# A change to a kernel

A Trainium2 kernel in raw Bass. Each change is traced through the code before it is run; then its result is given, and at the end why.

## The inputs

From the reference program:

~~~python
D_MODEL = 1024
BATCH = 1
SEQ = 512
DEPTH = 1
DEC_BATCH = 1
DEC_SEQ = 1024
PAST_LEN = 128
N_MEM = 256
GRID_W = 64
HEAD_DIM = 64
D_MIX = D_MODEL
D_SGU = D_MIX // 2
SGU_HEADS = D_SGU // HEAD_DIM
D_NA = D_MIX - D_SGU
NA_HEADS = D_NA // HEAD_DIM
D_IN = 2 * D_SGU + 3 * D_NA
CHUNK = 128
NA_KH_MAX = 8
NA_KW = 16
NA_QCOLS = 16
NA_KCOLS = 2 * NA_KW
N_COL_BLOCKS = GRID_W // NA_QCOLS
XA_HEADS = 4
XA_HEAD_DIM = 128
D_XA = XA_HEADS * XA_HEAD_DIM
N_GROUPS = 4
EXPERTS_PER_GROUP = 8
N_EXPERTS = N_GROUPS * EXPERTS_PER_GROUP
TOP_K_IN_GROUP = 2
D_EXPERT = 128
EPS = 1e-6
kernel_name = 'hymba_gmlp_natten_hmoe_encoder'
_drawn_inputs = setup_inputs
def setup_inputs(seed: int = 0) -> dict:
    key = jax.random.key(seed)
    ks = jax.random.split(key, 32)
    nrm = lambda k, shape, s: jax.random.normal(k, shape, jnp.float32) * s
    gain = lambda k, shape: 1.0 + 0.02 * jax.random.normal(k, shape, jnp.float32)
    L = DEPTH
    return {
        'x_prompt': nrm(ks[0], (BATCH, SEQ, D_MODEL), 1.0),
        'x_sample': nrm(ks[1], (DEC_BATCH, DEC_SEQ, D_MODEL), 1.0),
        'mem_prompt': nrm(ks[2], (BATCH, N_MEM, D_MODEL), 1.0),
        'mem_sample': nrm(ks[3], (DEC_BATCH, N_MEM, D_MODEL), 1.0),
        'g_mix': gain(ks[4], (L, D_MODEL)),
        'w_in': nrm(ks[5], (L, D_MODEL, D_IN), D_MODEL ** -0.5),
        'g_sgu_v': gain(ks[6], (L, D_SGU)),
        'sgu_w': nrm(ks[7], (L, SGU_HEADS, CHUNK, CHUNK), CHUNK ** -0.5),
        'sgu_b': 1.0 + nrm(ks[8], (L, SGU_HEADS, CHUNK), 0.02),
        'na_rpb': nrm(ks[9], (L, NA_HEADS, 2 * NA_KH_MAX - 1, 2 * NA_KW - 1), 0.1),
        'g_out_a': gain(ks[10], (L, D_SGU)),
        'g_out_b': gain(ks[11], (L, D_NA)),
        'w_out': nrm(ks[12], (L, D_MIX, D_MODEL), D_MIX ** -0.5),
        'g_xattn': gain(ks[13], (L, D_MODEL)),
        'g_mem': gain(ks[14], (L, D_MODEL)),
        'w_xq': nrm(ks[15], (L, D_MODEL, D_XA), D_MODEL ** -0.5),
        'w_xkv': nrm(ks[16], (L, D_MODEL, 2 * D_XA), D_MODEL ** -0.5),
        'w_xo': nrm(ks[17], (L, D_XA, D_MODEL), D_XA ** -0.5),
        'g_moe': gain(ks[18], (L, D_MODEL)),
        'w_router_group': nrm(ks[19], (L, D_MODEL, N_GROUPS), D_MODEL ** -0.5),
        'w_router_expert': nrm(ks[20], (L, D_MODEL, N_EXPERTS), D_MODEL ** -0.5),
        'w_exp_gate': nrm(ks[21], (L, N_EXPERTS, D_MODEL, D_EXPERT), D_MODEL ** -0.5),
        'w_exp_up': nrm(ks[22], (L, N_EXPERTS, D_MODEL, D_EXPERT), D_MODEL ** -0.5),
        'w_exp_down': nrm(ks[23], (L, N_EXPERTS, D_EXPERT, D_MODEL), D_EXPERT ** -0.5),
        'g_final': gain(ks[24], (D_MODEL,)),
    }
def setup_inputs(seed=0):
    import zlib
    import numpy as np
    out = dict(_drawn_inputs(seed))
    spreads = {}
    factors = {'g_sgu_v': 3.302,
     'sgu_b': 3.382,
     'g_out_a': 2.897,
     'g_out_b': 2.825,
     'g_xattn': 8.0,
     'g_mem': 5.429,
     'g_final': 8.114,
     'g_moe': 8.0}
    for name, (base, spread) in spreads.items():
        noise = np.random.default_rng([zlib.crc32(name.encode()), seed]).standard_normal(out[name].shape)
        drawn = base * np.exp(spread * noise) if base else spread * noise
        out[name] = __import__('jax').numpy.asarray(drawn.astype(out[name].dtype))
    for name, factor in factors.items():
        out[name] = (out[name] * factor).astype(out[name].dtype)
    return out
~~~

## The kernel

This version passes the check below. Parts that the changes do not touch are left out, as marked.

~~~python
import concourse.bass as bass
from concourse import mybir
from contextlib import ExitStack
F32 = mybir.dt.float32
F32R = mybir.dt.float32r
I32 = mybir.dt.int32
ALU = mybir.AluOpType
ACT = mybir.ActivationFunctionType
AX = mybir.AxisListType.X
P = 128
D = 1024
KT = D // P
SEQ_P, SEQ_S = 512, 1024
T = SEQ_P + SEQ_S
NT = T // P
CH = 512
NCH = T // CH
N_MEM = 256
HALF = 512
NH = 8
HD = 64
NPAIR = NH // 2
GW = 64
KC = 32
# ... lines 25 to 28 left out
KREL = 12
XH = 4
# ... lines 31 to 34 left out
MASKED = -1.0e30
NA_SCALE = HD ** -0.5
XA_SCALE = P ** -0.5
NA_GROUPS = [((0, 1), 4, False), ((0, 1), 0, False),
# ... lines 39 to 44 left out
def hymba_encoder(nc, a, y_prompt, y_sample):
    ctx = ExitStack()
    with ctx:
        def sem(name):
            return ctx.enter_context(nc.semaphore(name))
        def pair(name):
            return [sem(f"{name}_{j}") for j in range(2)]
        used = [0]
        def at(kb, *shape, dt=F32):
            used[0] += 1
            base = nc.sbuf_base + (-nc.sbuf_base) % 32
            return nc.alloc_sbuf_tensor_at(f"at_{kb}_{used[0]}".replace(".", "_"), [P, *shape], dt, offset=base + int(kb * 1024))[:]
        bank = [ctx.enter_context(nc.psum_tensor(f"bank{i}", [P, 512], F32)) for i in range(8)]
        def dram(name, shape, dt=F32):
            return nc.dram_tensor(name, shape, dt, kind="Internal").ap()
        y_mix = dram("y_mix", [T, 2 * HALF])
        v_att = dram("v_att", [T, HALF])
        rpb_pad = dram("rpb_pad", [NH * 15, 96])
        xn_moe = dram("xn_moe", [T, D])
        slot_tok = dram("slot_tok", [NBLK * P, 1], I32)
        y_exp = dram("y_exp", [NBLK * P, D])
        ident = at(192, P)
# ... lines 67 to 71 left out
        ms = small[:, 64:96]
        ms_eps = small[:, 96:128]
        rs = small[:, 128:160]
        na_st = small[:, 160:192]
        xa_st = small[:, 192:224]
# ... lines 77 to 88 stand in the diff
        na_bias = at(96, NPAIR, 3, KREL, KC)
        na_bias_row = at(114, NPAIR, 3, KREL, KC)
        w_qk = [at(132 + 4 * j, KT, P) for j in range(2)]
        w_qk_hi = [at(kb, KT, P, dt=F32R) for kb in (140, 194)]
        w_qk_lo = [at(132 + 4 * j, KT, P, dt=F32R) for j in range(2)]
        xT_hi = at(0, KT, T, dt=F32R)
        xT_lo = at(48, KT, T, dt=F32R)
        bias_src = at(200, 3, 15, KC)
        pad_t = at(206, 96)
        qk = at(144, NH, T)
        vals = at(0, NKG * 4, HALF)
# ... lines 100 to 103 left out
        H = at(0, NT, D)
        w_out = [at(48 + 16 * n, KT, HALF) for n in range(2)]
        w_out_hi = [at(kb, KT, HALF, dt=F32R) for kb in (80, 128)]
        w_out_lo = [at(48 + 16 * n, KT, HALF, dt=F32R) for n in range(2)]
        y_cat = [at(96 + 4 * j, D) for j in range(2)]
        x_res = [at(104 + 4 * j, D) for j in range(2)]
        y_T = [at(112 + 4 * j, KT, P) for j in range(2)]
        y_hi = [at(176 + 4 * j, KT, P, dt=F32R) for j in range(2)]
        y_lo = [at(112 + 4 * j, KT, P, dt=F32R) for j in range(2)]
        yb_junk = at(198, HALF)
        mem_in = [at(120 + 4 * j, D) for j in range(2)]
        w_xkv = at(144, KT, D)
        mem_T = at(176, KT, 4 * P)
        k_mem = at(128, XH, 4 * P)
        v_mem = at(136, 4, HALF)
        hs = [at(194 + 4 * j, D) for j in range(2)]
        w_xq = at(80, KT, HALF)
        w_xo = at(144, XH, D)
        h_T = at(176, KT, CH)
# ... lines 123 to 126 left out
        r_T = [at(168 + 4 * j, KT, P) for j in range(2)]
        w_rt = at(202, KT, NG + NE)
# ... lines 129 to 148 left out
        before = at(182.5, P)
# ... lines 150 to 155 left out
        w_gu = [at(kb, 2, KT, FE) for kb in slots_kb]
        w_dn = [at(kb + 8, D) for kb in slots_kb]
        x_g = [at(144 + 4 * j, D) for j in range(2)]
        x_gT = [at(152 + 4 * j, KT, P) for j in range(2)]
# ... lines 160 to 162 left out
        y_st = [at(164 + 4 * j, D) for j in range(2)]
        y_g = [[at(144 + 8 * j + 4 * n, D) for n in range(2)] for j in range(2)]
        out_st = [at(160 + 4 * j, D) for j in range(2)]
        gf_row = at(172, D)
        blk = ctx.enter_context(nc.Block())
        w_in_here = [sem(f"w_in_here_{n}") for n in range(3)]
        consts_here = sem("consts_here")
        sgu_w_here = sem("sgu_w_here")
        x_here = pair("x_here")
        w_qk_here = pair("w_qk_here")
        pad_here, bias_here = sem("pad_here"), sem("bias_here")
        vals_here = [sem(f"vals_here_{n}") for n in range(NKG // 2)]
        v_stored, ya_stored = pair("v_stored"), pair("ya_stored")
        na_stored = pair("na_stored")
# ... lines 177 to 183 stand in the diff
                             "mix_bias", "ya_mul", "ya_sq", "ya_eps", "ya_rs", "yan_ready"))
        att_done, att_copied = sem("att_done"), sem("att_copied")
        qk_done, qk_evac_v, qk_evac_s = pair("qk_done"), pair("qk_evac_v"), pair("qk_evac_s")
        hi_made, lo_made = sem("hi_made"), sem("lo_made")
# ... lines 188 to 192 left out
        y_here, xr_here = pair("y_here"), pair("xr_here")
        yb_ready, yt_done = pair("yb_ready"), pair("yt_done")
        yT_evac, wo_done, h_added = sem("yT_evac"), sem("wo_done"), pair("h_added")
        mem_here = pair("mem_here")
        n_sq, n_eps, n_rs, n_ready, nt_done, nt_evac = (sem(n) for n in ("n_sq", "n_eps", "n_rs", "n_ready", "nt_done", "nt_evac"))
        xn_stored = pair("xn_stored")
# ... lines 199 to 206 left out
        xg_here = pair("xg_here")
        xgt_done, xgt_evac, gu_done, e_silu, e_act, et_done, et_evac, y_done, y_evac_s, y_evac_v = (
            sem(n) for n in ("xgt_done", "xgt_evac", "gu_done", "e_silu", "e_act", "et_done", "et_evac", "y_done", "y_evac_s", "y_evac_v"))
        y_sent, all_sent, unused_filled = pair("y_sent"), sem("all_sent"), sem("unused_filled")
        f_add, f_out = sem("f_add"), sem("f_out")
        yg_here, out_sent = pair("yg_here"), pair("out_sent")
# ... lines 213 to 223 left out
        for c in range(NCH):
            nxt = []
            if c + 1 < NCH:
                stages += [("T", norms.index(("h", TPC * (c + 1) + n))) for n in range(TPC)]
                nxt = [("q", c + 1, h) for h in range(XH)]
            stages += [("S", 8 * c + s) for s in range(4)]
            for s in range(8):
                if s < len(nxt):
                    stages.append(("mm", len(groups)))
                    groups.append(nxt[s])
# ... lines 234 to 272 left out
        def expert_blocks(eng, body):
            rounds = NE // RING
            for n in range(RING):
                body(n, n // 2, n, 0, False)
            with eng.Fori(1, rounds - 1) as r:
                for n in range(RING):
                    body(RING * r + n, RING // 2 * r + n // 2, n, r, False)
            for n in range(RING):
                r = rounds - 1
                body(RING * r + n, RING // 2 * r + n // 2, n, r, n == RING - 1)
        def overflow_blocks(eng, body):
            used = eng.value_load(over_n[0:1, 0:1], min_val=0, max_val=NOVER)
            with eng.Fori(0, NOVER // 4) as i:
                for n in range(4):
                    with eng.If(used > 4 * i + n):
                        body(NE + 4 * i + n, NE // 2 + 2 * i + n // 2, n, NE // RING + i)
# ... lines 289 to 302 stand in the diff
            dve.wait_ge(hi_made, place + 1)
            nc.vector.tensor_tensor(lo, x, hi.bitcast(F32), ALU.subtract).then_inc(lo_made, 1)
        def split_products(out, terms):
            for k, (w_hi, w_lo, x_hi, x_lo) in enumerate(terms):
                nc.tensor.matmul(out, w_hi, x_hi, start=(k == 0), stop=False)
                nc.tensor.matmul(out, w_lo, x_hi, start=False, stop=False)
                last = nc.tensor.matmul(out, w_hi, x_lo, start=False, stop=(k == len(terms) - 1))
            return last
        def first_then_loop(eng, n, body):
            body(0)
            with eng.Fori(1, n) as i:
                body(i)
        def tiles(eng, body, pairs=NT // 2):
            for j in range(2):
                body(0, j, False)
            with eng.Fori(1, pairs - 1) as i:
                for j in range(2):
# ... lines 320 to 325 stand in the diff
            def column(name):
                return a[name][0].rearrange("(k p) -> p k", p=P)
            sp.dma_start(sgu_nat, a["sgu_w"][0].rearrange("h p q -> p h q")).then_inc(sgu_w_here, 16)
            sp.dma_start(g_mix, column("g_mix"), allow_slow_non_contiguous=True).then_inc(consts_here, 16)
# ... lines 330 to 336 left out
            sp.dma_start(w_uvv[1], w_in[:, :, HALF:2 * HALF]).then_inc(w_in_here[1], 16)
            sp.dma_start(w_uvv[0], w_in[:, :, 0:HALF]).then_inc(w_in_here[0], 16)
            sp.dma_start(w_uvv[2], w_in[:, :, 4 * HALF:5 * HALF]).then_inc(w_in_here[2], 16)
            rpb = a["na_rpb"][0]
            sp.wait_ge(fill_made, 1)
            sp.dma_start(pad_t[0:NH * 15, 39:55], rpb.rearrange("h r c -> (h r) c")[:, 7:23]).then_inc(pad_here, 16)
            sp.wait_ge(pad_here, 16)
            sp.dma_start(rpb_pad, pad_t[0:NH * 15, :]).then_inc(pad_here, 16)
            sp.wait_ge(pad_here, 32)
            sp.wait_ge(fill_made, 2)
            pad = rpb_pad.rearrange("(h r) c -> h r c", r=15)
            spread = 0
            for qc in range(QC):
                dst = bias_src[qc:P:QC]
                for kind in range(3):
# ... lines 352 to 354 left out
                    elif kind == 2 and qc > 8:
                        d, s = dst[:, 2, :, QC:KC], rpb[:, :, 15 - qc:31 - qc]
                    else:
                        d, s = dst[:, kind], pad[:, :, start:start + KC]
# ... lines 359 to 378 stand in the diff
            for j in range(2):
                sp.wait_ge(v_stored[j], 16 * NT // 2)
                sp.wait_ge(qk_done[j], NH // 2)
            for g in range(NKG):
# ... lines 383 to 385 left out
            for n in range(2):
                cols = a["w_out"][0][:, n * HALF:(n + 1) * HALF]
                sp.dma_start(w_out[n], cols.rearrange("(k p) n -> p k n", p=P)).then_inc(w_out_here, 16)
            def head_pair(hp):
                for g in range(NKG):
                    sp.wait_ge(o_evac, 4 * (NKG * hp + g + 1))
                    for half in range(2):
                        dst = y_mix[g * GTOK:(g + 1) * GTOK, bass.ds(HALF + (2 * hp + half) * HD, HD)]
                        sp.dma_start(dst.rearrange("(n q) d -> q n d", n=4),
                                     na_o[g % 2][half * HD:(half + 1) * HD]).then_inc(na_stored[g % 2], 16)
            first_then_loop(sp, NPAIR, head_pair)
# ... lines 397 to 399 left out
            def load_rows(i, j, x_rows):
                sp.wait_ge(yt_done[j], i)
                sp.dma_start(y_cat[j], y_mix[bass.ds((2 * i + j) * P, P)]).then_inc(y_here[j], 16)
# ... lines 403 to 415 left out
            with sp.Fori(2, NT // 2) as i:
                for j in range(2):
                    load_rows(i, j, a["x_sample"][0][bass.ds(i * GTOK - SEQ_P, GTOK)])
# ... lines 419 to 423 left out
            def load_expert(e, n, used):
                if used is not None:
                    sp.wait_ge(y_done, used)
                one = slice(e, e + 1) if isinstance(e, int) else bass.ds(e, 1)
# ... lines 428 to 435 left out
            for n in range(first_moe, len(norms)):
# ... lines 437 to 439 left out
                if t == TPC - 1:
                    sp.wait_ge(mm_done, n_groups["q", NCH - 1, XH - 1] + 1)
# ... lines 442 to 445 left out
            with sp.Fori(0, NE // RING - 1) as r:
# ... lines 447 to 449 left out
            def load_overflow(b, half, n, r):
                e = sp.value_load(over_e[0:1, bass.ds(b - NE, 1)], min_val=0, max_val=NE - 1)
# ... lines 452 to 465 left out
        def _(pool):
            xp, xsm = a["x_prompt"][0], a["x_sample"][0]
            for j in range(2):
                pool.dma_start(x_in[j], xp[j * P:(j + 1) * P]).then_inc(x_here[j], 16)
            pool.memset(neg_half, -0.5).then_inc(const_made, 1)
            pool.memset(eps, EPS).then_inc(const_made, 1)
            pool.memset(ident, 0.0).then_inc(ident_made, 1)
            pool.wait_ge(ident_made, 1)
            pool.affine_select(out=ident, in_=ident, compare_op=ALU.not_equal, fill=1.0, base=0,
                               pattern=[[-1, P]], channel_multiplier=1).then_inc(ident_made, 1)
            pool.wait_ge(const_made, 2)
            def rsqrt(col, squares, n_sq, eps_sem, n_eps, out_sem):
                pool.wait_ge(squares, n_sq)
                pool.tensor_tensor(ms_eps[:, col:col + 1], ms[:, col:col + 1], eps, ALU.add).then_inc(eps_sem, 1)
# ... lines 480 to 486 stand in the diff
            def tile_work(i, j, last, next_rows):
                t = 2 * i + j
                if j == 0:
# ... lines 490 to 500 left out
            pool.tensor_scalar(bias_src, bias_src, -1.0, 0.0, ALU.mult, ALU.add).then_inc(bias_neg, 1)
            with pool.Fori(1, NT // 2 - 1) as i:
                for j in range(2):
# ... lines 504 to 509 stand in the diff
                pool.memset(q_diag[j], 0.0).then_inc(diag_zero, 1)
            pool.wait_ge(diag_zero, 2)
            for j in range(2):
                pool.wait_ge(qk_evac_v[j], 2 * (NH // 2))
                pool.wait_ge(qk_evac_s[j], NH // 2)
# ... lines 515 to 521 left out
            first_then_loop(pool, NPAIR, head_pair)
            def rsqrt_pair(i, j):
                n = i + 1 + NT // 2
                rsqrt(j, x_sq[j], n, x_eps[j], n, x_rs[j])
            tiles(pool, lambda i, j, last: rsqrt_pair(i, j))
            for n in range(len(norms)):
                rsqrt(4 + n % 2, n_sq, n + 1, n_eps, n + 1, n_rs)
            pool.wait_ge(mm_done, n_groups["q", NCH - 1, XH - 1] + 1)
# ... lines 530 to 544 left out
            for k in range(2):
                for t in range(NT):
                    pool.indirect_dma_start(out=slot_tok, out_offset=bass.IndirectOffsetOnAxis(ap=slot[:, k, t:t + 1], axis=0),
# ... lines 548 to 553 left out
            def gather(rows, j):
                pool.indirect_dma_start(out=x_g[j], out_offset=None, in_=xn_moe,
                                        in_offset=bass.IndirectOffsetOnAxis(ap=rows, axis=0)).then_inc(xg_here[j], 16)
# ... lines 557 to 566 left out
            def gather_y(t):
                if t >= 2:
                    pool.wait_ge(f_add, 2 * (t - 1))
                for k in range(2):
                    pool.indirect_dma_start(out=y_g[t % 2][k], out_offset=None, in_=y_exp,
                                            in_offset=bass.IndirectOffsetOnAxis(ap=slot[:, k, t:t + 1], axis=0)).then_inc(yg_here[t % 2], 16)
# ... lines 573 to 575 left out
                    gather_y(t + 1)
                n = len(norms) + t
                rsqrt(4 + n % 2, n_sq, n + 1, n_eps, n + 1, n_rs)
        @blk.scalar
# ... lines 580 to 594 stand in the diff
                if not last:
                    square_x(*nxt)
                act.wait_ge(v_done, t + 1)
                act.wait_ge(vn_ready, t)
                nc.scalar.activation(v_g, bank[2][:], ACT.Gelu_apprx_tanh).then_inc(v_gelu, 1)
                act.wait_ge(v_gelu, t + 1)
                act.wait_ge(ya_sq, t)
                nc.scalar.activation(sq_junk, v_g, ACT.Square, scale=HALF ** -0.5,
                                     accum_out=ms[:, 2:3]).then_inc(v_sq, 1)
                act.wait_ge(u_done, t + 1)
# ... lines 605 to 611 stand in the diff
                act.wait_ge(att_copied, t + 1)
                act.dma_start(v_att[bass.ds(t * P, P)], v_st[j]).then_inc(v_stored[j], 16)
                act.wait_ge(ya_mul, t + 1)
                act.wait_ge(v_sq, t + 1)
                nc.scalar.activation(sq_junk, y_a, ACT.Square, scale=HALF ** -0.5,
                                     accum_out=ms[:, 3:4]).then_inc(ya_sq, 1)
                act.wait_ge(yan_ready, t + 1)
                for r in range(2):
                    dst = y_mix[bass.ds(i * GTOK, GTOK), 0:HALF].rearrange("(n r c) d -> n r c d", n=4, r=QROWS)
                    act.dma_start(dst[:, 2 * j + r], y_an[j][r * GW:(r + 1) * GW]).then_inc(ya_stored[j], 16)
            tiles(act, tile_work)
# ... lines 623 to 625 left out
            def split_w(i, j):
                act.wait_ge(w_qk_here[j], 16 * (i + 1))
                act.wait_ge(qk_done[j], i)
                make_hi(act, split_w_qk(i, j), w_qk_hi[j], w_qk[j])
            act.wait_ge(att_done, NT)
# ... lines 631 to 638 stand in the diff
                    nc.scalar.activation(qk[:, 2 * i + j, CH:2 * CH], bank[3 * j + 1][:], ACT.Copy).then_inc(qk_evac_s[j], 1)
                    if not last:
                        split_w(i + 1, j)
            channel_tiles(0)
            with act.Fori(1, NH // 2 - 1) as i:
                channel_tiles(i)
            channel_tiles(NH // 2 - 1, True)
            def head_pair(hp):
                base = NSTEP * hp
                def exps(s):
                    width = len(NA_GROUPS[s // 2][0]) * P
                    act.wait_ge(s_min, base + s + 1)
                    for n in range(2):
                        p = na_p[s % 2][:, n, 0:width]
                        nc.scalar.activation(p, p, ACT.Exp, bias=na_st[:, 2 * (s % 2) + n:2 * (s % 2) + n + 1], scale=-1.0,
                                             accum_out=na_st[:, 4 + 2 * (s % 2) + n:5 + 2 * (s % 2) + n]).then_inc(p_exp, 1)
                def evac_pT(s):
# ... lines 656 to 658 left out
                    nc.scalar.activation(na_pT[s % 2][:, 0, 0:width], bank[4][:, 0:width], ACT.Copy).then_inc(pt_evac_s, 1)
# ... lines 660 to 666 left out
            make_hi(act, split_w_out(0), w_out_hi[0], w_out[0])
            with act.Fori(1, NPAIR) as hp:
                head_pair(hp)
            def square_y(i, j):
                act.wait_ge(y_here[j], 16 * (i + 1))
                act.wait_ge(x_sq[1 - j], NT // 2 + i + j)
                nc.scalar.activation(yb_junk, y_cat[j][:, HALF:], ACT.Square, scale=HALF ** -0.5,
                                     accum_out=ms[:, j:j + 1]).then_inc(x_sq[j], 1)
            def split_y_tile(i, j):
                t = 2 * i + j
                act.wait_ge(yT_evac, 2 * (t + 1))
                make_hi(act, split_y(t), y_hi[j], y_T[j])
            square_y(0, 0)
# ... lines 680 to 691 stand in the diff
            def wait_source(eng, n):
                kind, t = norms[n]
                if kind == "mem":
                    eng.wait_ge(mem_here[n % 2], 16 * (n // 2 + 1))
                elif kind == "h":
                    eng.wait_ge(h_added[t % 2], 2 * (t // 2 + 1))
                else:
                    eng.wait_ge(mm_evac, n_groups["xo", t, 1] + 1)
            act.wait_ge(x_sq[1], NT)
            for what, n in order:
                if what == "pre":
# ... lines 703 to 708 left out
                    nc.scalar.activation(hs[n % 2], source(n), ACT.Square, scale=D ** -0.5,
                                         accum_out=ms[:, 4 + n % 2:5 + n % 2]).then_inc(n_sq, 1)
                elif what == "S":
# ... lines 712 to 714 left out
                    for h in range(2):
                        k = 2 * (n % 4) + h
                        nc.scalar.activation(p_x[n % 4][:, h], bank[6 + n % 2][:, h * N_MEM:(h + 1) * N_MEM], ACT.Exp,
                                             bias=xa_st[:, 8 + k:9 + k], scale=XA_SCALE,
                                             accum_out=xa_st[:, 16 + k:17 + k]).then_inc(px_exp, 1)
                elif what == "PT":
# ... lines 721 to 724 left out
                    nc.scalar.activation(pT_x[:, 2 * hp:2 * hp + 2, :, t * P:(t + 1) * P],
                                         bank[2 + n % 2][:].rearrange("p (h m t) -> p h m t", h=2, m=2), ACT.Copy).then_inc(ptx_evac, 1)
# ... lines 727 to 730 left out
            def expert(b, half, n, r, last=False):
# ... lines 732 to 735 left out
                nc.scalar.activation(y_st[n % 2][:, 0:HALF], bank[5][:], ACT.Copy).then_inc(y_evac_s, 1)
                act.wait_ge(y_evac_s, b + 1)
                act.wait_ge(y_evac_v, b + 1)
                act.dma_start(y_exp[bass.ds(b * P, P)], y_st[n % 2]).then_inc(y_sent[n % 2], 16)
# ... lines 740 to 746 left out
            nc.scalar.activation(xa_st[:, 0:1], xa_st[:, 0:1], ACT.Copy).then_inc(all_sent, 1)
            for t in range(NT):
# ... lines 749 to 751 left out
                n = len(norms) + t
                nc.scalar.activation(out_st[t % 2], H[:, t], ACT.Square, scale=D ** -0.5,
                                     accum_out=ms[:, 4 + n % 2:5 + n % 2]).then_inc(n_sq, 1)
        @blk.vector
# ... lines 756 to 762 stand in the diff
                nc.vector.tensor_copy(sgu_wT[:, 4 * n:4 * n + 4], bank[n][:].rearrange("p (h q) -> p h q", h=4)).then_inc(sgu_evac, 1)
# ... lines 764 to 780 stand in the diff
                if not last:
                    scale_x(*nxt)
                dve.wait_ge(v_rs, t + 1)
                dve.wait_ge(mix_done, t)
                nc.vector.scalar_tensor_tensor(v_n, v_g, rs[:, 2:3], gv_row, ALU.mult, ALU.mult).then_inc(vn_ready, 1)
                if not last:
                    evac_xT(*nxt)
                dve.wait_ge(mix_done, t + 1)
                dve.wait_ge(ya_mul, t)
                nc.vector.tensor_tensor(mixed.rearrange("p (h d) -> p h d", h=NH), bank[5][:].rearrange("p (h d) -> p h d", h=NH),
                                        sgu_b.unsqueeze(2).to_broadcast([P, NH, HD]), ALU.add).then_inc(mix_bias, 1)
# ... lines 792 to 794 left out
                nc.vector.tensor_tensor(y_a, mixed, u_g, ALU.mult).then_inc(ya_mul, 1)
                dve.wait_ge(ya_rs, t + 1)
                dve.wait_ge(ya_stored[j], 32 * i)
                nc.vector.tensor_scalar(y_an[j], y_a, rs[:, 3:4], None, ALU.mult).then_inc(yan_ready, 1)
            tiles(dve, tile_work)
            for j in range(2):
                dve.wait_ge(ya_stored[j], 16 * 2 * NT // 2)
                dve.wait_ge(v_stored[j], 16 * NT // 2)
            def split_w(i, j):
                make_lo(dve, split_w_qk(i, j), w_qk_lo[j], w_qk[j], w_qk_hi[j])
# ... lines 805 to 812 stand in the diff
                    for n in (0, 2):
                        nc.vector.tensor_copy(qk[:, 2 * i + j, n * CH:(n + 1) * CH], bank[3 * j + n][:]).then_inc(qk_evac_v[j], 1)
                    if not last:
                        split_w(i + 1, j)
            channel_tiles(0)
            with dve.Fori(1, NH // 2 - 1) as i:
                channel_tiles(i)
            channel_tiles(NH // 2 - 1, True)
            dve.wait_ge(bias_here, 16 * 3 * QC + 16 * 2 * NH * QROWS)
            def head_pair(hp):
                base = NSTEP * hp
                def scores(s):
                    keys, first, row_masked = NA_GROUPS[s // 2]
                    width = len(keys) * P
                    kind = s % 2
                    bias = (na_bias_row if row_masked else na_bias)[:, hp, kind:kind + 2, first:first + width // KC]
                    for n in range(2):
# ... lines 830 to 832 left out
                        nc.vector.scalar_tensor_tensor(
                            na_p[s % 2][:, n, 0:width].rearrange("p (r c) -> p r c", c=KC),
                            bank[2 * (s % 2) + n][:, 0:width].rearrange("p (r c) -> p r c", c=KC), -NA_SCALE,
                            bias[:, n], ALU.mult, ALU.add).then_inc(s_biased, 1)
# ... lines 837 to 846 left out
                def evac_o(s):
# ... lines 848 to 852 left out
                    for half in range(2):
# ... lines 854 to 856 left out
                        nc.vector.tensor_tensor(na_o[g % 2][rows, 2 * (s % 2):2 * (s % 2) + 2], o, r, ALU.mult).then_inc(o_evac, 1)
# ... lines 858 to 865 left out
            make_lo(dve, split_w_out(0), w_out_lo[0], w_out[0], w_out_hi[0])
            with dve.Fori(1, NPAIR) as hp:
                head_pair(hp)
            def scale_y(i, j):
                dve.wait_ge(x_rs[j], NT // 2 + i + 1)
                nc.vector.tensor_scalar(y_cat[j][:, HALF:], y_cat[j][:, HALF:], rs[:, j:j + 1], None, ALU.mult).then_inc(yb_ready[j], 1)
            def gain_evac(dst, n, gain, done):
                g = gain[:, 4 * n:4 * n + 4].unsqueeze(2).to_broadcast([P, 4, P])
                nc.vector.tensor_tensor(dst, bank[n][:].rearrange("p (k t) -> p k t", k=4), g, ALU.mult).then_inc(done, 1)
            def evac_yT(i, j):
                dve.wait_ge(yt_done[j], i + 1)
                dve.wait_ge(wo_done, 2 * i)
                for n in range(2):
# ... lines 879 to 901 stand in the diff
                    src = mem_in[n % 2] if norms[n][0] == "mem" else H[:, norms[n][1]]
                    nc.vector.tensor_scalar(hs[n % 2], src, rs[:, 4 + n % 2:5 + n % 2], None, ALU.mult).then_inc(n_ready, 1)
                elif what == "T":
                    kind, t = norms[n]
# ... lines 906 to 918 left out
                elif what == "mm":
# ... lines 920 to 922 left out
                    if kind == "xo":
                        t, half = which
                        cols = slice(half * HALF, (half + 1) * HALF)
# ... lines 926 to 932 left out
                elif what == "S":
# ... lines 934 to 939 left out
                    nc.vector.tensor_scalar(xa_st[:, 8 + k:10 + k], xa_st[:, k:k + 2], -XA_SCALE, None, ALU.mult).then_inc(sx_neg, 1)
                elif what == "px":
# ... lines 942 to 946 left out
                    nc.vector.tensor_tensor(p_x[n % 4], p_x[n % 4], r, ALU.mult).then_inc(px_ready, 1)
            done = [0]
            def step(ins):
                done[0] += 1
                ins.then_inc(route, 1)
                dve.wait_ge(route, done[0])
            def over_tokens(v, n):
                return v.unsqueeze(2).to_broadcast([P, NT, n])
            def first_max(out, scores, peak, order_of, tmp, best):
                n = scores.shape[-1]
                step(nc.vector.tensor_tensor(tmp, scores, over_tokens(peak, n), ALU.is_equal))
                step(nc.vector.tensor_tensor(tmp, tmp, order_of.unsqueeze(1).to_broadcast([P, NT, n]), ALU.mult))
# ... lines 959 to 1029 left out
            def expert(b, half, n, r, ahead):
# ... lines 1031 to 1033 left out
                nc.vector.tensor_tensor(act_e[n % 2], silu_g, bank[2][:, FE:2 * FE], ALU.mult).then_inc(e_act, 1)
# ... lines 1035 to 1038 left out
                nc.vector.tensor_copy(y_st[n % 2][:, HALF:], bank[6][:]).then_inc(y_evac_v, 1)
# ... lines 1040 to 1046 left out
            def add_experts(t):
                dve.wait_ge(yg_here[t % 2], 32 * (t // 2 + 1))
                for k in range(2):
                    if k == 1:
                        dve.wait_ge(f_add, 2 * t + 1)
                    nc.vector.scalar_tensor_tensor(H[:, t], y_g[t % 2][k], gate[:, k, t:t + 1], H[:, t], ALU.mult, ALU.add).then_inc(f_add, 1)
            add_experts(0)
            for t in range(NT):
# ... lines 1055 to 1058 left out
                nc.vector.scalar_tensor_tensor(out_st[t % 2], H[:, t], rs[:, 4 + n % 2:5 + n % 2], gf_row, ALU.mult, ALU.mult).then_inc(f_out, 1)
        @blk.tensor
        def _(pe):
            def transposes(banks, src, blocks, done, waits=()):
                for s, w in waits:
                    pe.wait_ge(s, w)
                for k in range(blocks):
                    last = nc.tensor.transpose(banks[k // 4][:, (k % 4) * P:(k % 4 + 1) * P], src(k), ident)
                last.then_inc(done, 1)
            pe.wait_ge(ident_made, 2)
            pe.wait_ge(sgu_w_here, 16)
            for n in range(2):
                for h in range(4 * n, 4 * n + 4):
                    last = nc.tensor.transpose(bank[n][:, (h % 4) * P:(h % 4 + 1) * P], sgu_nat[:, h], ident)
                last.then_inc(sgu_t, 1)
            pe.wait_ge(sgu_evac, 2)
            def transpose_x(i, j):
# ... lines 1076 to 1104 stand in the diff
                    mm = nc.tensor.matmul(bank[5][:, h * HD:(h + 1) * HD], sgu_wT[:, h], v_n[:, h * HD:(h + 1) * HD],
# ... lines 1106 to 1113 stand in the diff
                for j in range(2):
                    pe.wait_ge(lo_made, split_w_qk(i, j) + 1)
                    pe.wait_ge(qk_evac_v[j], 2 * i)
# ... lines 1117 to 1122 stand in the diff
            first_then_loop(pe, NH // 2, channel_tiles)
            for j in range(2):
                pe.wait_ge(qk_evac_v[j], NH)
                pe.wait_ge(qk_evac_s[j], NH // 2)
            def head_pair(hp):
# ... lines 1128 to 1141 left out
                def transpose_p(s):
# ... lines 1143 to 1146 left out
                    for n in range(2):
                        for k in range(nk):
                            last = nc.tensor.transpose(bank[4 + n][:, k * P:(k + 1) * P], na_p[s % 2][:, n, k * P:(k + 1) * P], ident)
                    last.then_inc(pt_done, 1)
                def values(s):
# ... lines 1152 to 1157 left out
                    for n in range(2):
                        for k, kg in enumerate(keys):
                            last = nc.tensor.matmul(bank[6 + s % 2][:, n * P:(n + 1) * P], na_pT[s % 2][:, n, k * P:(k + 1) * P],
                                                    vals[:, 4 * kg + 2 * (s % 2) + n, bass.ds(hp * P, P)],
# ... lines 1162 to 1170 left out
            first_then_loop(pe, NPAIR, head_pair)
            for j in range(2):
                pe.wait_ge(na_stored[j], 16 * 2 * NPAIR * NKG // 2)
            def transpose_y(i, j):
                pe.wait_ge(yb_ready[j], i + 1)
                pe.wait_ge(yT_evac, 2 * (2 * i + j))
                for k in range(KT):
                    last = nc.tensor.transpose(bank[k // 4][:, (k % 4) * P:(k % 4 + 1) * P], y_cat[j][:, k * P:(k + 1) * P], ident)
                last.then_inc(yt_done[j], 1)
            transpose_y(0, 0)
            def out_tile(i, j, last):
                if j == 0:
                    transpose_y(i, 1)
                elif not last:
                    transpose_y(i + 1, 0)
                t = 2 * i + j
                pe.wait_ge(lo_made, split_y(t) + 1)
                pe.wait_ge(h_added[j], 2 * i)
                for n in range(2):
                    mm = split_products(bank[2 + 2 * j + n][:], [(y_hi[j][:, k], y_lo[j][:, k], w_out_hi[n][:, k], w_out_lo[n][:, k])
                                                                 for k in range(KT)])
                mm.then_inc(wo_done, 1)
# ... lines 1193 to 1262 left out
            pe.wait_ge(ptx_evac, 8 * NCH)
# ... lines 1264 to 1267 left out
            nc.tensor.transpose(bank[2][:, 0:NBLK], slot_rows_f[0:NBLK], ident[0:NBLK, 0:NBLK]).then_inc(rows_T, 1)
# ... lines 1269 to 1275 left out
            def expert(b, half, n, r, ahead):
# ... lines 1277 to 1284 left out
                nc.tensor.transpose(bank[4][:, 0:P], act_e[n % 2], ident).then_inc(et_done, 1)
# ... lines 1286 to 1315 left out
~~~

## The check

Each version is built for the chip and then run in the instruction-level simulator with its race detector on. The run must end, and the outputs must be finite and agree with the reference within bounds. A version can fail by a data race, a semaphore race, a deadlock, NaN or inf, wrong values, a read of memory that it has not written, or a refusal by the build. The simulator fills memory that was never written with NaN and refuses most reads of bytes that still belong to an earlier tile. The race detector takes semaphore waits and drains, with what follows from them, as order. Queue order serves between TensorE's matmuls and transposes, except in the row-tile case below; on another engine it does not order a compute instruction's write after an earlier compute instruction's read, whatever the distance. It also counts as data races, when nothing orders them, two engines on one PSUM bank and 32-partition quadrant, reads included; two matmuls from different row tiles of one tiling mode into one bank and quadrant; and two Pool instructions in which different Q7 cores both read or both write the same 16 partitions, the cores being counted from each operand's start partition. A wait on an engine's compute instruction covers its earlier compute instructions. Most reads of SBUF or PSUM bytes last written under another tensor's name are refused, padding included.

## Change 1, to the kernel above

~~~diff
--- before.py
+++ after.py
@@ -77,12 +77,15 @@
         w_uvv = [at(16 * n, KT, HALF) for n in range(3)]
         xT = at(48, KT, T)
         x_in = [at(144 + 4 * j, D) for j in range(2)]
-        xs = [at(152 + 4 * j, D) for j in range(2)]
-        xf = [at(160 + 4 * j, KT, P) for j in range(2)]
+        w_uvv_lo = [at(16 * n, KT, HALF, dt=F32R) for n in range(3)]
+        w_uvv_hi = [at(96 + 16 * n, KT, HALF, dt=F32R) for n in range(3)]
+        x_hi = [at(152 + 4 * j, KT, P, dt=F32R) for j in range(2)]
+        x_lo = [at(160 + 4 * j, KT, P, dt=F32R) for j in range(2)]
         v_g, v_n, u_g, mixed, y_a = (at(168 + 2 * n, HALF) for n in range(5))
         y_an = [at(178 + 2 * j, HALF) for j in range(2)]
         v_st = [at(182 + 2 * j, HALF) for j in range(2)]
         sq_junk = at(186, HALF)
+        x_junk0, x_junk = at(168, D), at(188, D)
         sgu_nat = at(188, NH, P)
         sgu_wT = at(194, NH, P)
         gv_row = at(198, HALF)
@@ -177,7 +180,6 @@
         const_made, ident_made, fill_made, bias_neg = (sem(n) for n in ("const_made", "ident_made", "fill_made", "bias_neg"))
         x_sq, x_eps, x_rs, xs_ready, xt_done = (pair(n) for n in ("x_sq", "x_eps", "x_rs", "xs_ready", "xt_done"))
         xf_evac = sem("xf_evac")
-        xT_copied = pair("xT_copied")
         sgu_t, sgu_evac = sem("sgu_t"), sem("sgu_evac")
         v_done, u_done, v_gelu, u_gelu, v_sq, v_eps, v_rs, vn_ready, mix_done, mix_bias, ya_mul, ya_sq, ya_eps, ya_rs, yan_ready = (
             sem(n) for n in ("v_done", "u_done", "v_gelu", "u_gelu", "v_sq", "v_eps", "v_rs", "vn_ready", "mix_done",
@@ -289,14 +291,19 @@
         NSTEP = 2 * NKG
         def na_steps():
             return [(2 * g + n, g, (2 * n, 2 * n + 1)) for g in range(NKG) for n in range(2)]
+        W_UVV_PLACE = {1: 0, 0: 2, 2: 3}
+        def split_x(t):
+            return 1 if isinstance(t, int) and t == 0 else 3 + t
         def split_xT(n):
-            return n
+            return 3 + NT + (0 if n == 0 else n + 1)
         def split_w_qk(i, j):
-            return NCH + 2 * i + j
+            if isinstance(i, int) and i == 0 and j == 0:
+                return split_xT(0) + 1
+            return 3 + NT + NCH + 2 * i + j
         def split_w_out(n):
-            return NCH + NH + n
+            return 3 + NT + NCH + NH + n
         def split_y(t):
-            return NCH + NH + 2 + t
+            return 3 + NT + NCH + NH + 2 + t
         def make_hi(act, place, hi, x):
             nc.scalar.activation(hi, x, ACT.Copy).then_inc(hi_made, 1)
         def make_lo(dve, place, lo, x, hi):
@@ -320,6 +327,14 @@
                     body(i, j, False)
             for j in range(2):
                 body(pairs - 1, j, j == 1)
+        def out_tiles(eng, body):
+            for j in range(2):
+                body(0, j, False, False)
+            with eng.Fori(1, NT // 2 - 1) as i:
+                for j in range(2):
+                    body(i, j, False, False)
+            for j in range(2):
+                body(NT // 2 - 1, j, j == 1, True)
         @blk.sync
         def _(sp):
             w_in = a["w_in"][0].rearrange("(k p) n -> p k n", p=P)
@@ -359,20 +374,27 @@
                     sp.dma_start(d, s).then_inc(bias_here, 16)
                     spread += 16
             sp.wait_ge(bias_here, spread)
-            sp.wait_ge(bias_neg, 1)
-            sp.wait_ge(fill_made, 3)
-            for h in range(NH):
+            def channel_tiles(i):
+                for j in range(2):
+                    sp.wait_ge(qk_done[j], i)
+                    sp.dma_start(w_qk[j], w_in[:, :, bass.ds(2 * HALF + (2 * i + j) * P, P)]).then_inc(w_qk_here[j], 16)
+            def spread_bias(h):
                 for qr in range(QROWS):
                     p0 = (h % 2) * HD + qr * QC
                     src = bias_src[h * QC:(h + 1) * QC]
                     sp.dma_start(na_bias[p0:p0 + QC, h // 2], src[:, :, 3 - qr:15 - qr]).then_inc(bias_here, 16)
                     sp.dma_start(na_bias_row[p0:p0 + QC, h // 2, :, qr:qr + 8], src[:, :, 3:11]).then_inc(bias_here, 16)
-            def channel_tiles(i):
-                for j in range(2):
-                    sp.wait_ge(qk_done[j], i)
-                    sp.dma_start(w_qk[j], w_in[:, :, bass.ds(2 * HALF + (2 * i + j) * P, P)]).then_inc(w_qk_here[j], 16)
-            first_then_loop(sp, NH // 2, channel_tiles)
-            sp.wait_ge(fill_made, 4)
+            sp.wait_ge(att_done, NT)
+            channel_tiles(0)
+            sp.wait_ge(bias_neg, 2)
+            for h in range(NH // 2):
+                spread_bias(h)
+            channel_tiles(1)
+            for h in range(NH // 2, NH):
+                spread_bias(h)
+            with sp.Fori(2, NH // 2) as i:
+                channel_tiles(i)
+            sp.wait_ge(fill_made, 3)
             for b in range(NE, NBLK):
                 sp.dma_start(y_exp[b * P:(b + 1) * P].rearrange("p (a c) -> p a c", c=256),
                              zeros.unsqueeze(1).to_broadcast([P, D // 256, 256])).then_inc(unused_filled, 16)
@@ -480,7 +502,7 @@
                 pool.wait_ge(eps_sem, n_eps)
                 pool.tensor_tensor(rs[:, col:col + 1], ms_eps[:, col:col + 1], neg_half, ALU.pow).then_inc(out_sem, 1)
             def load_x(rows, i, j):
-                pool.wait_ge(xs_ready[j], i)
+                pool.wait_ge(xt_done[j], i)
                 pool.dma_start(x_in[j], rows).then_inc(x_here[j], 16)
             def norm_x(i, j):
                 rsqrt(j, x_sq[j], i + 1, x_eps[j], i + 1, x_rs[j])
@@ -504,6 +526,8 @@
                     tile_work(i, j, False, lambda j: xsm[bass.ds((2 * (i + 1) + j) * P - SEQ_P, P)])
             for j in range(2):
                 tile_work(NT // 2 - 1, j, j == 1, None)
+            pool.wait_ge(att_done, NT)
+            pool.memset(na_bias_row, -MASKED).then_inc(bias_neg, 1)
             for j in range(2):
                 pool.wait_ge(qk_done[j], NH // 2)
             for j in range(2):
@@ -580,15 +604,25 @@
         def _(act):
             def square_x(i, j):
                 act.wait_ge(x_here[j], 16 * (i + 1))
-                act.wait_ge(xt_done[j], i)
-                nc.scalar.activation(xs[j], x_in[j], ACT.Square, scale=D ** -0.5,
-                                     accum_out=ms[:, j:j + 1]).then_inc(x_sq[j], 1)
-            def copy_xT(i, j):
+                first = isinstance(i, int) and i == 0 and j == 0
+                if not first:
+                    act.wait_ge(sgu_t, 2)
+                    act.wait_ge(x_sq[1 - j], i + j)
+                nc.scalar.activation(x_junk0 if first else x_junk, x_in[j], ACT.Square,
+                                     scale=D ** -0.5, accum_out=ms[:, j:j + 1]).then_inc(x_sq[j], 1)
+            def split_w_in(n):
+                act.wait_ge(w_in_here[n], 16)
+                make_hi(act, W_UVV_PLACE[n], w_uvv_hi[n], w_uvv[n])
+            def split_x_tile(i, j):
                 t = 2 * i + j
                 act.wait_ge(xf_evac, 2 * (t + 1))
-                nc.scalar.activation(xT[:, :, bass.ds(t * P, P)], xf[j], ACT.Copy).then_inc(xT_copied[j], 1)
+                act.wait_ge(att_done, 2 * i)
+                make_hi(act, split_x(t), x_hi[j], xT[:, :, bass.ds(t * P, P)])
             square_x(0, 0)
-            copy_xT(0, 0)
+            split_w_in(1)
+            split_x_tile(0, 0)
+            split_w_in(0)
+            split_w_in(2)
             def tile_work(i, j, last):
                 t = 2 * i + j
                 nxt = (i, 1) if j == 0 else (i + 1, 0)
@@ -605,7 +639,7 @@
                 act.wait_ge(ya_mul, t)
                 nc.scalar.activation(u_g, bank[3][:], ACT.Gelu_apprx_tanh).then_inc(u_gelu, 1)
                 if not last:
-                    copy_xT(*nxt)
+                    split_x_tile(*nxt)
                 act.wait_ge(att_done, t + 1)
                 act.wait_ge(v_stored[j], 16 * i)
                 nc.scalar.activation(v_st[j], bank[4][:], ACT.Copy).then_inc(att_copied, 1)
@@ -631,8 +665,9 @@
             act.wait_ge(mix_done, NT)
             for n in range(NCH):
                 make_hi(act, split_xT(n), xT_hi[:, :, n * CH:(n + 1) * CH], xT[:, :, n * CH:(n + 1) * CH])
-            for j in range(2):
-                split_w(0, j)
+                if n == 0:
+                    split_w(0, 0)
+            split_w(0, 1)
             def channel_tiles(i, last=False):
                 for j in range(2):
                     act.wait_ge(qk_done[j], i + 1)
@@ -680,12 +715,13 @@
             act.wait_ge(pt_done, NPAIR * NSTEP)
             make_hi(act, split_w_out(1), w_out_hi[1], w_out[1])
             split_y_tile(0, 0)
-            def out_tile(i, j, last):
+            square_y(0, 1)
+            def out_tile(i, j, last, last_pair):
+                if not last_pair:
+                    square_y(i + 1, j)
                 if not last:
-                    nxt = (i, 1) if j == 0 else (i + 1, 0)
-                    square_y(*nxt)
-                    split_y_tile(*nxt)
-            tiles(act, out_tile)
+                    split_y_tile(*((i, 1) if j == 0 else (i + 1, 0)))
+            out_tiles(act, out_tile)
             def source(n):
                 kind, t = norms[n]
                 return mem_in[n % 2] if kind == "mem" else H[:, t]
@@ -756,7 +792,6 @@
         def _(dve):
             nc.vector.memset(pad_t, MASKED).then_inc(fill_made, 1)
             nc.vector.memset(bias_src, MASKED).then_inc(fill_made, 1)
-            nc.vector.memset(na_bias_row, -MASKED).then_inc(fill_made, 1)
             nc.vector.memset(zeros, 0.0).then_inc(fill_made, 1)
             for n in range(2):
                 dve.wait_ge(sgu_t, n + 1)
@@ -764,17 +799,23 @@
             dve.wait_ge(consts_here, 16 * 8)
             def scale_x(i, j):
                 dve.wait_ge(x_rs[j], i + 1)
-                nc.vector.tensor_scalar(xs[j], x_in[j], rs[:, j:j + 1], None, ALU.mult).then_inc(xs_ready[j], 1)
+                nc.vector.tensor_scalar(x_in[j], x_in[j], rs[:, j:j + 1], None, ALU.mult).then_inc(xs_ready[j], 1)
             def evac_xT(i, j):
                 dve.wait_ge(xt_done[j], i + 1)
-                dve.wait_ge(att_done, 2 * i)
-                dve.wait_ge(xT_copied[j], i)
+                t = 2 * i + j
                 for n in range(2):
                     g = g_mix[:, 4 * n:4 * n + 4].unsqueeze(2).to_broadcast([P, 4, P])
-                    nc.vector.tensor_tensor(xf[j][:, 4 * n:4 * n + 4], bank[n][:].rearrange("p (k t) -> p k t", k=4), g,
+                    nc.vector.tensor_tensor(xT[:, 4 * n:4 * n + 4, bass.ds(t * P, P)], bank[n][:].rearrange("p (k t) -> p k t", k=4), g,
                                             ALU.mult).then_inc(xf_evac, 1)
+                dve.wait_ge(att_done, 2 * i)
+                make_lo(dve, split_x(t), x_lo[j], xT[:, :, bass.ds(t * P, P)], x_hi[j])
+            def split_w_in(n):
+                make_lo(dve, W_UVV_PLACE[n], w_uvv_lo[n], w_uvv[n], w_uvv_hi[n])
             scale_x(0, 0)
+            split_w_in(1)
             evac_xT(0, 0)
+            split_w_in(0)
+            split_w_in(2)
             def tile_work(i, j, last):
                 t = 2 * i + j
                 nxt = (i, 1) if j == 0 else (i + 1, 0)
@@ -805,8 +846,9 @@
             for n in range(NCH):
                 c = slice(n * CH, (n + 1) * CH)
                 make_lo(dve, split_xT(n), xT_lo[:, :, c], xT[:, :, c], xT_hi[:, :, c])
-            for j in range(2):
-                split_w(0, j)
+                if n == 0:
+                    split_w(0, 0)
+            split_w(0, 1)
             def channel_tiles(i, last=False):
                 for j in range(2):
                     dve.wait_ge(qk_done[j], i + 1)
@@ -879,23 +921,25 @@
                     gain_evac(y_T[j][:, 4 * n:4 * n + 4], n, g_out, yT_evac)
             def split_y_tile(i, j):
                 make_lo(dve, split_y(2 * i + j), y_lo[j], y_T[j], y_hi[j])
-            scale_y(0, 0)
+            for j in range(2):
+                scale_y(0, j)
             evac_yT(0, 0)
             make_lo(dve, split_w_out(1), w_out_lo[1], w_out[1], w_out_hi[1])
             split_y_tile(0, 0)
-            def add_rows(i, j, last):
+            def add_rows(i, j, last, last_pair):
                 if not last:
                     nxt = (i, 1) if j == 0 else (i + 1, 0)
-                    scale_y(*nxt)
                     evac_yT(*nxt)
                     split_y_tile(*nxt)
+                if not last_pair:
+                    scale_y(i + 1, j)
                 t = 2 * i + j
                 dve.wait_ge(wo_done, t + 1)
                 dve.wait_ge(xr_here[j], 32 * (i + 1))
                 for n in range(2):
                     cols = slice(n * HALF, (n + 1) * HALF)
                     nc.vector.tensor_tensor(H[:, t, cols], bank[2 + 2 * j + n][:], x_res[j][:, cols], ALU.add).then_inc(h_added[j], 1)
-            tiles(dve, add_rows)
+            out_tiles(dve, add_rows)
             for what, n in order:
                 if what == "pre":
                     dve.wait_ge(n_rs, n + 1)
@@ -1076,29 +1120,30 @@
                 pe.wait_ge(xs_ready[j], i + 1)
                 pe.wait_ge(xf_evac, 2 * (2 * i + j))
                 for k in range(KT):
-                    last = nc.tensor.transpose(bank[k // 4][:, (k % 4) * P:(k % 4 + 1) * P], xs[j][:, k * P:(k + 1) * P], ident)
+                    last = nc.tensor.transpose(bank[k // 4][:, (k % 4) * P:(k % 4 + 1) * P], x_in[j][:, k * P:(k + 1) * P], ident)
                 last.then_inc(xt_done[j], 1)
-            def project(i, j, out, w, done):
-                for k in range(KT):
-                    last = nc.tensor.matmul(out[:], xf[j][:, k], w[:, k], start=(k == 0), stop=(k == KT - 1))
-                last.then_inc(done, 1)
+            def project(i, j, out, n, done):
+                split_products(out[:], [(x_hi[j][:, k], x_lo[j][:, k], w_uvv_hi[n][:, k], w_uvv_lo[n][:, k])
+                                        for k in range(KT)]).then_inc(done, 1)
             transpose_x(0, 0)
             def tile_work(i, j, last):
                 t = 2 * i + j
-                pe.wait_ge(xf_evac, 2 * (t + 1))
-                pe.wait_ge(w_in_here[1], 16)
+                first = isinstance(t, int) and t == 0
+                pe.wait_ge(lo_made, split_x(t) + 1)
                 pe.wait_ge(v_gelu, t)
-                project(i, j, bank[2], w_uvv[1], v_done)
-                pe.wait_ge(w_in_here[0], 16)
+                project(i, j, bank[2], 1, v_done)
+                if first:
+                    pe.wait_ge(lo_made, W_UVV_PLACE[0] + 1)
                 pe.wait_ge(u_gelu, t)
-                project(i, j, bank[3], w_uvv[0], u_done)
+                project(i, j, bank[3], 0, u_done)
                 if j == 0:
                     transpose_x(i, 1)
                 elif not last:
                     transpose_x(i + 1, 0)
-                pe.wait_ge(w_in_here[2], 16)
+                if first:
+                    pe.wait_ge(lo_made, W_UVV_PLACE[2] + 1)
                 pe.wait_ge(att_copied, t)
-                project(i, j, bank[4], w_uvv[2], att_done)
+                project(i, j, bank[4], 2, att_done)
                 pe.wait_ge(vn_ready, t + 1)
                 pe.wait_ge(mix_bias, t)
                 for h in range(NH):
@@ -1106,8 +1151,6 @@
                                           start=True, stop=True)
                 mm.then_inc(mix_done, 1)
             tiles(pe, tile_work)
-            for j in range(2):
-                pe.wait_ge(xT_copied[j], NT // 2)
             pe.wait_ge(mix_bias, NT)
             pe.wait_ge(att_copied, NT)
             def channel_tiles(i):
@@ -1117,6 +1160,8 @@
                     pe.wait_ge(qk_evac_s[j], i)
                     for n in range(NCH):
                         c = slice(n * CH, (n + 1) * CH)
+                        if isinstance(i, int) and i == 0 and j == 0:
+                            pe.wait_ge(lo_made, split_xT(n) + 1)
                         last = split_products(bank[3 * j + n][:], [(w_qk_hi[j][:, k], w_qk_lo[j][:, k], xT_hi[:, k, c], xT_lo[:, k, c])
                                                                    for k in range(KT)])
                     last.then_inc(qk_done[j], 1)
~~~

### Trace

1. Diff, in order.
 - Buffers: `xs` and `xf` go. New are `w_uvv_lo` (0..48 KiB, over `w_uvv`), `w_uvv_hi` (96..144), `x_hi` (152..160), `x_lo` (160..168), `x_junk0` (168..172) and `x_junk` (188..192).
 - `xT_copied` goes.
 - The place numbers for `hi_made`/`lo_made` are redone, with `split_x` and `W_UVV_PLACE`. `out_tiles` is new, with a `last_pair` flag.
 - sync: the bias spread and the `w_qk` loads move behind `att_done`. `bias_neg` is awaited at 2, and `fill_made` for zeros at 3.
 - gpsimd: `load_x` waits `xt_done`; the `na_bias_row` memset comes here.
 - scalar: squares go to junk; splits of `w_uvv` and x are added; the xT/w_qk split order changes; `square_y` moves.
 - vector: `x_in` is scaled in place, xT is written directly, lo parts are made; `scale_y` moves.
 - tensor: three-product `project`, with `lo_made` waits.

2. Do the place numbers match issue order? NT = 12, NCH = 3.
 - scalar issues w1 (0), x tile 0 (1), w0 (2), w2 (3), then tiles 1..11 at 3+t, giving 4..14.
 - After that come xT(0) = 15, w_qk(0,0) = 16, xT(1) = 17, xT(2) = 18, w_qk(0,1) = 3+12+3+1 = 19, w_qk(1,0) = 20, w_qk(3,1) = 25, w_out 26 and 27, y from 28.
 - vector makes its lo parts in the same order, since `evac_xT(0, 0)` sits between `split_w_in(1)` and `split_w_in(0)`.
 The numbers agree.

3. Aliases at 96..144: na_bias (96..114), na_bias_row (114..132), w_qk (132..140) and w_qk_hi[0] (140..144) all lie over `w_uvv_hi`.
 - sync has `sp.wait_ge(att_done, NT)` before either kind of load, and gpsimd has the same wait before the memset.
 - scalar waits `att_done` NT and `mix_done` NT before its splits.
 The last read of `w_uvv_hi` is the twelfth attention projection, so every overwrite is ordered. `bias_neg` reaches 2 by the negation and then the memset, both on gpsimd, before the spread. `fill_made` has three increments left, matching 3.

4. Is the junk safe? `x_junk0` covers v_g and v_n, which are first written after `v_done` and `v_rs`, both downstream of `x_sq[0]`.
 - `x_junk` covers sgu_nat, whose readers end at `act.wait_ge(sgu_t, 2)`.
 - Successive junk writes wait `x_sq[1 - j] >= i + j`: (0,1) needs x_sq[0] = 1, (1,0) needs x_sq[1] = 1, (5,1) needs x_sq[0] = 6.
 Each is the square just before.

5. `x_in` in place: scalar's square precedes `x_rs`, which precedes vector's scale; tensor's transposes wait `xs_ready`; the reload waits `xt_done[j] >= i`. Could `ms[:, j]` be rewritten before gpsimd reads it? `x_here[j]` for pair i follows `xt_done[j]`, which follows `x_rs[j]` of the previous pair, so it cannot. Where `load_x` is called inside gpsimd's `tile_work` is left out.

6. First-phase loop, tile 0: vector scales tile 1, makes v_n, writes xT, waits `att_done` 0, then `hi_made` 5.
 - scalar issues that hi after gelu of u (needs `ya_mul` 0), so it arrives.
 - Middle trip, tile 5, next (3,0): vector waits `att_done` 6. Tensor's attention projection of tile 5 needs `att_copied` 5 and a transpose with `xs_ready[0]` 4 and `xf_evac` 12, all already supplied by then.
 - In the last tile nothing is split.
 `x_hi` and `x_lo` rewrites are behind `att_done` 2i, which covers tile 2i-2 of the same buffer.

7. xT to xT_hi/xT_lo: xT_hi lies over `w_uvv_lo`, closed by `att_done` NT. xT_lo in place follows `hi_made`. Tensor at (0,0) waits `lo_made` 17, then 16, 18, 19 for the three chunks; at j = 1 it waits 20. Banks 0..5 are freed by `mix_bias` NT and `att_copied` NT, with scalar's gelu reads earlier on its queue. The waits that replaced `xT_copied` hold.

8. Output phase, scalar's printed order: `square_y(0, 0)`, the remaining head pairs' work, `make_hi(... w_out(1))`, `split_y_tile(0, 0)`, and only then `square_y(0, 1)`. Vector's order: `scale_y(0, 0)`, `scale_y(0, 1)`, then `evac_yT(0, 0)`. Do these two orders admit each other?
 - vector, `scale_y(0, 1)`: `dve.wait_ge(x_rs[j], NT // 2 + i + 1)` is x_rs[1] >= 7.
 - x_rs[1] stands at 6 after the first phase (pairs 0..5). The seventh comes from gpsimd `rsqrt_pair(0, 1)`, which waits x_sq[1] >= 7.
 - x_sq[1] also stands at 6. The seventh comes only from scalar's `square_y(0, 1)`.
 - scalar reaches that after `split_y_tile(0, 0)`, which has `act.wait_ge(yT_evac, 2 * (t + 1))`, that is yT_evac >= 2.
 - yT_evac is raised by `gain_evac(... yT_evac)` inside `evac_yT(0, 0)`, which vector issues after `scale_y(0, 1)`.

9. Is there an escape? The old code scaled only (0,0) before `evac_yT(0, 0)`, and squared (0,1) inside `out_tile`, after the first split; vector scaled (0,1) in `add_rows`, after its first split. The new scalar placement keeps the square after the split while vector's scale moved ahead of the evacuation. The Trainium skill's overview of the architecture says each engine has its own instruction stream and that they meet only through semaphores; its PSUM page calls the ScalarE and VectorE queues strict FIFO. Neither stream can skip a blocked wait. No other printed line raises `yT_evac`, and x_sq[1] totals NT = 12 by `act.wait_ge(x_sq[1], NT)`, exactly six squares per phase. So the ring vector → gpsimd → scalar → vector stays closed.

10. Remaining y loop: the order (0,0), (0,1), (1,0), ... fits `x_sq[1 - j] >= NT//2 + i + j`, and reloads pass through `yt_done`, so the ms and rs columns would be safe. These lines are never reached.

11. Weighing: the first phase and the channel projection look ordered, with legal operands. The ring in step 8 does not depend on timing: it stands on every schedule, before the first output tile. The forecast is a hang with vector at x_rs[1] >= 7, gpsimd at x_sq[1] >= 7 and scalar at yT_evac >= 2, and tensor waiting for the first y split.

Verdict before the run: it deadlocks (chance of passing: 3 in 100).

### Result

The version deadlocked.

~~~text
DeadlockException: Deadlock detected!
simulate(): machine quiescent with 9 timeline(s) still parked — deadlock:
  Core 0: DVE waits for PL, PL waits for ACT, ACT waits for DVE.
  The program has branches, so an instruction said to be still to come may never run.
  Core 0: DVE is stuck at I-4122 (TensorScalarPtr, kernel.py:913): x_rs_1 (Sem129) is 6 and must be >= 7. PL I-1304 (TensorTensor, kernel.py:503) would add 1, but comes 1 instruction after I-1302, where PL is stuck; 2 more instructions would add to it.
  Core 0: PL is stuck at I-1302 (TensorTensor, kernel.py:501): x_sq_1 (Sem125) is 6 and must be >= 7. ACT I-2491 (Activation, kernel.py:708) would add 1, but comes 2 instructions after I-2488, where ACT is stuck; 2 more instructions would add to it.
  Core 0: ACT is stuck at I-2488 (Activation, kernel.py:308): yT_evac (Sem187) is 0 and must be >= 2. DVE I-4125 (TensorTensor, kernel.py:916) would add 1, but comes 2 instructions after I-4122, where DVE is stuck; 11 more instructions would add to it.
  Core 0: PE is stuck at I-7144 (EventSemaphore, just before kernel.py:1223): yb_ready_1 (Sem184) is 0 and must be >= 1. DVE I-4122 (TensorScalarPtr, kernel.py:913) would add 1, but DVE is stuck at it; 2 more instructions would add to it.
  Core 0: SP is stuck at I-621 (DMACopy, kernel.py:428): h_added_0 (Sem189) is 0 and must be >= 2. DVE I-4
~~~

## Trying a fix

Step 8 found it: DVE at x_rs_1 >= 7, PL at x_sq_1 >= 7 and ACT at yT_evac >= 2 are its three waits, and PE's yb_ready_1 hangs on the first. ACT must issue `square_y(0, 1)` before `split_y_tile(0, 0)`. The SP line is cut off.

~~~diff
--- before.py
+++ after.py
@@ -715,6 +715,6 @@
             act.wait_ge(pt_done, NPAIR * NSTEP)
             make_hi(act, split_w_out(1), w_out_hi[1], w_out[1])
+            square_y(0, 1)
             split_y_tile(0, 0)
-            square_y(0, 1)
             def out_tile(i, j, last, last_pair):
                 if not last_pair:
~~~

The moved square needs only y_here[1] and x_sq[0] >= 7, given by `square_y(0, 0)`, so x_rs[1] reaches 7 without waiting for the evacuation. SP stands past the first pair's loads. In the loop each square already precedes the split, and reloads follow `yt_done[j]`, which protects ms and rs. All counts stay. The remaining risk is a race or wrong value that the hang hid, partly in left-out loads; it looks small. Chance of passing: 88 in 100.

The patched version passed the check.

The run confirms that the swap opens the ring and that no further fault stood behind it in the simulator; the patched version was not run on a chip. The patch cures the fault and keeps the change's `scale_y` placement and its squares in the loop; only `square_y(0, 1)` moved. Only ACT's issue order changed, with no new wait, and the printed code shows no second place to mend. The forecast's "SP stands past the first pair's loads" leaned on left-out lines.

## Why change 1 failed

The rule is that an in-order queue must issue what another engine needs before it waits on what that engine issues afterwards. The Trainium skill's PSUM page calls the ScalarE, VectorE and GpSimdE queues strict FIFO, so a chip would hang on the same waits (not run). Before the change, `scale_y` for (0, 1) stood in `add_rows`, after the first evacuation and split, so ACT could split tile 0 and then square tile 1.

The trace in hindsight. Steps 8 and 9 decided it, and the message bore out their ring.

Step 11 is false in "tensor waiting for the first y split": PE is stuck at yb_ready_1, 0 needing 1, because `transpose_y(i, 1)` precedes the `lo_made` wait in `out_tile`. Step 6 is false for j = 1 in "covers tile 2i-2 of the same buffer": that buffer's earlier tile is 2i-1, which `att_done` 2i also covers. Step 8 is false in "the remaining head pairs' work": scalar's head-pair loop ends before `square_y(0, 0)`, and only `act.wait_ge(pt_done, NPAIR * NSTEP)` stands between that square and the `make_hi` of `split_w_out(1)`; the ring does not rest on it.

Step 10 is false in "These lines are never reached": PE is stuck inside `out_tile`, at `transpose_y(i, 1)`, and SP waits for h_added_0 >= 2, which only tile 0's sums raise, so it is already past the first pair's loads.

Step 5 leaned on left-out Pool lines. The patched version's pass supports the conclusions of steps 2 to 7, and that of step 10 on the ms and rs columns, for the simulator only.

To carry over. When instructions are reordered on any engine, in a prologue or elsewhere, list the waits and increments of every engine in the new order and follow each blocked wait to its producer. Here the scale moved ahead of the evacuation while its square stayed behind the split that needs that evacuation.
